# Gated attention block with windowed and dilated heads in split fp16

A Trainium2 kernel in Tile, and a series of changes to it. Each change is traced through the code, then its result is given.

The kernel normalises `x`, keeps it as an fp16 high and low part in `XH` and `XL`, and runs 14 attention units of eight pairs each, followed by a tail that computes merge gates, branch products and the output product. Each large product uses fp16 halves: ScalarE writes the scaled high part, VectorE the remainder, and TensorE accumulates into PSUM. Work is emitted through `at`, which puts a call on a heap with a time, and `until`, which pops every call whose time has come; the times therefore fix the order in which instructions are written. Results that must outlive their SBUF space go to DRAM tiles such as `mgd`, `ytd` and `xsd` by DMAs issued from `nc.sync`. Tile derives the semaphores and slot waits, so what remains for the code is that every write is emitted before the reads that need it, and that every tile's readers are emitted early enough for its slot or its pool to be handed on.

## The inputs

The reference program's inputs, by name, type and shape:

~~~text
x: float32 [1, 2048, 1024]
norm_gain: float32 [1, 1024]
w_in: float32 [1, 1024, 8448]
q_norm_a: float32 [1, 64]
k_norm_a: float32 [1, 64]
q_norm_b: float32 [1, 64]
k_norm_b: float32 [1, 64]
sink_a: float32 [1, 8]
rel_bias: float32 [32, 32]
w_branch_a: float32 [1, 512, 1024]
w_branch_b: float32 [1, 512, 1024]
b_merge: float32 [1, 2, 1024]
w_out: float32 [1, 1024, 1024]
~~~

## The kernel

This version passes the check below. Parts that the changes do not touch are left out, as marked.

~~~python
from contextlib import ExitStack
import heapq
import numpy as np
import concourse.bass as bass
import concourse.tile as tile
from concourse import mybir
from concourse.masks import make_identity
F32 = mybir.dt.float32
F16 = mybir.dt.float16
I32 = mybir.dt.int32
AF = mybir.ActivationFunctionType
OP = mybir.AluOpType
AX = mybir.AxisListType
PSUM = bass.MemoryType.PSUM
DRAM = bass.MemoryType.DRAM
S = 2048
D = 1024
NT = S // 128
NCH = D // 128
HD = 64
EPS = 1e-6
DIL = (1, 4, 16)
QKE = 2.0 ** -22
PSC = 2.0 ** 14
VSC = 2.0 ** -20
SX = 2.0 ** 10
SE = S + 256
DCS = (3, 1, 5, 0, 4, 2)
BCS = (0, 4, 1, 5, 2, 6, 3, 7)
def unit_order():
    us = [("A", 0, 0)]
    for p in range(4):
        us.append(("B", p, 1))
        if p == 0:
            us.append(("A", 1, 0))
        us.append(("B", p, 2))
        us.append(("B", p, 0))
    return us
UNITS = unit_order()
NU = len(UNITS)
NPAIR = 8 * NU
V_ONES = 0.309
EVAC = (0.015, 0.023, 0.099)
NORM = (0.028, 0.113, 0.32, 0.626, 0.713, 0.904, 0.962, 1.026, 1.16)
LS = 2.887
LAGS = {'A': (-0.223, 0.015, 0.019, 0.144, 0.268, 0.319, 0.448), 'B': (-0.156, -0.129, 0.042, 0.183, 0.195, 0.386, 0.525)}
LV = {'A': 1.129, 'B': 1.704}
OUT = 0.007
B_LAST = 0.763
DRAIN = 0.8
A_MERGE = (0.109, 0.212, 0.51, 0.69, 1.43, 0.749)
B_MERGE = (-0.037, 0.152, 0.424, 0.471, 0.751, 1.068)
Y_PART = (-0.097, 0.483, 0.656, 0.953, 1.115)
GATE = (-0.128, -0.047, 0.168)
W_STEP = (0.12, 0.47, 1.879, 0.445, 4.347, 0.146, 0.342)
W_MAX = (3.762, 3.936)
G_PREP = (5.906, 6.685, 7.13, 7.702, 7.791, 7.85, 7.961)
N_PREP = (6.311, 7.15, 7.753)
B_GAP = (0.248, 0.154, 0.237)
Y_MAX = (0.22, 0.766, 0.839)
X_SQ = (5.098, 1.401, 9.779, 2.051)
X_CH = (9.3, 2.65, 1.024, 0.955, 1.155, 1.305)
X_ST = (1.3, 0.179)
X_G = (7.5, 15.282, 45.87)
X_GP = (2.1, 5.694, 7.094, 7.694, 8.894, 10.194)
X_W = (14.0, 38.0, 48.0, 1.1, 4.8, 5.2, 6.3, 0.6, 50.255)
X_WARM = (24, 16, 16, 16, 12)
S_STEP = (0.121, 0.232)
X_JOB = (11.346, 18.815, 36.347, 48.945, 53.354, 65.134, 72.97, 79.944)
S_AHEAD = 106.0
X_TH = (0.8, 2.173, 3.5)
T_Y = (2.0, 0.828, 1.796, 1.5, 2.961, 27.803, -3.575, 0.945, 2.687, 1.6, 2.398)
T_P = ((0, 0.12, 0.03), (1, 2.435, 27.0), (2, 40.0, 64.0), (3, 75.819, 100.053), (4, 111.811, 133.755))
T_O = ((0, 20.0, 29.204), (1, 51.187, 68.0), (2, 79.998, 104.0), (3, 172.288, 179.97))
T_G = (139.235, 156.834, 149.333, 155.724)
T_S = (2.0, 11.0, 0.85, 1.387, 0.75, 1.48, 1.48, 1.3, 3.264)
T_SX = (0.07, 0.05)
T_H = (142.0, 2.0, 0.02)
T_GATE = (0.1, 0.1, 0.9, 1.0, 1.0)
T_W = (0.3, 5.531, 1.1, 9.0, 0.9, 15.5, 16.5, 16.718, 0.9, 0.8)
T_B = (20.021, 6.3, 1.384, 0.952)
T_BR = (7.0, 0.95, 20.0, 9.16, 30.284)
T_A = (0.382, 0.004, 1.805, 0.8, 1.073)
T_M = (16.603, 14.087, 2.0, 2.0, 1.075)
T_OUT = (0.1, 0.1, 1.431, 2.0)
FILLS = ((2, None, (2, 2, 4, 5)), (3, 0, (8, 9, 10, 12)), (4, 1, (17, 18, 20, 21)), (5, 2, (24, 25, 26, 28)), (6, 3, (32, 35, 37, 38)), (7, 4, (40, 41, 42, 44)), (9, 6, (57, 59, 60, 61)), (10, 7, (64, 65, 66, 68)), (11, 10, (88, 89, 90, 92)), (8, 13, (116, 116, 118, 118)))
XT_BUFS = 14
KQ_BUFS = 3
VT_BUFS = 12
PT_BUFS = 4
N_BIAS_A = 384
N_BIAS_B = 256
def block_kernel(tc, x, w_units, w_gate, w_mrg, w_brn, w_out, w_bra, gain, qkg, sink, bias_a, bias_b, b_merge, out):
    nc = tc.nc
    V = nc.vector
    A = nc.scalar
    G = nc.gpsimd
    T = nc.tensor
    es = ExitStack()
    cst = es.enter_context(tc.tile_pool(name="cst", bufs=1))
    xs = ExitStack()
    xp = xs.enter_context(tc.tile_pool(name="xp", bufs=1, side="right"))
    wp = es.enter_context(tc.tile_pool(name="wp", bufs=2))
    us = es.enter_context(tc.tile_pool(name="us", bufs=1))
    sx = es.enter_context(tc.tile_pool(name="sx", bufs=1))
    main = ExitStack()
    sm = main.enter_context(tc.tile_pool(name="sm", bufs=4))
    ubuf = us.tile([128, 192], F32, name="ubuf")
    ucount = [0]
    def ucol():
        ucount[0] += 1
        return ubuf[:, ucount[0] - 1:ucount[0]]
    dr = es.enter_context(tc.tile_pool(name="dr", bufs=1, space=DRAM))
    done = set()
    idf = cst.tile([128, 128], F32, name="idf")
    make_identity(nc, idf[:])
    ones = cst.tile([128, 128], F32, name="ones")
    V.memset(ones[:], 1.0)
    XH = xp.tile([128, NCH, SE], F16, name="XH")
    XL = xp.tile([128, NCH, SE], F16, name="XL")
    gn = cst.tile([128, NCH], F32, name="gn")
    def pow2(mx, name):
        m = sm.tile([128, 1], F32, name="pw_m")
        V.tensor_scalar(m[:], mx, 2.0 ** -14, None, OP.max)
        p = sm.tile([128, 1], F32, name="pw_p")
        V.tensor_scalar(p[:].bitcast(I32), m[:].bitcast(I32), 0x7F800000, None, OP.bitwise_and)
        r = sm.tile([128, 1], F32, name="pw_r")
# ... lines 128 to 134 left out
    def raw_tile():
        return wp.tile([128, NCH, 384], F32, name="wraw", bufs=1)
    def w_load(u, parts=(0, 1, 2, 3)):
        if u not in wtiles:
            wtiles[u] = [raw_tile()]
        raw = wtiles[u][0]
        src, n = (w_units[u], 384) if u < NU else (w_mrg[u - NU], 256)
        for i in parts:
            nc.sync.dma_start(out=raw[:, 2 * i:2 * i + 2, :n], in_=src[:, 2 * i:2 * i + 2, :])
    def gains(raw, c0, n):
        v = raw[:, c0:c0 + 2, :n]
        G.tensor_tensor(v, v, gn[:, c0:c0 + 2].unsqueeze(2).to_broadcast([128, 2, n]), OP.mult)
    def w_gain(u, i):
        gains(wtiles[u][0], 2 * i, 384 if u < NU else 256)
    held = [False, True]
    def norm_sum(sq, n=4):
# ... lines 151 to 156 left out
    def norm_pow(ps):
        held[0] = False
        m = sm.tile([128, 1], F32, name="wm1")
        V.tensor_reduce(m[:], ps, AX.X, OP.add)
        V.tensor_scalar(m[:], m[:], 2.0 ** -28, None, OP.max)
        p = sm.tile([128, 1], F32, name="pw_p")
        V.tensor_scalar(p[:].bitcast(I32), m[:].bitcast(I32), -0.5, float(0x5F3759DF), OP.mult, OP.add)
        V.tensor_scalar(p[:].bitcast(I32), p[:].bitcast(I32), 0x7F800000, None, OP.bitwise_and)
        s = ucol()
        inv = ucol()
        V.tensor_scalar(s[:], p[:], 2.0 ** 14, None, OP.mult)
        V.reciprocal(inv[:], s[:])
        return s, inv
    def w_square(u, i):
        raw = wtiles[u][0]
        if i == 0:
            wtiles[u] += [wp.tile([128, NCH, 384], F16, name="wh"), wp.tile([128, NCH, 384], F16, name="wl"),
                          sm.tile([128, 4], F32, name="wsq")]
        n = 384 if u < NU else 256
        c = slice(2 * i, 2 * i + 2)
        A.activation(wtiles[u][2][:, c, :n], raw[:, c, :n], AF.Square, accum_out=wtiles[u][3][:, i:i + 1])
# ... lines 178 to 182 left out
    def w_pow(u):
        raw, wh, wl, ps = wtiles[u]
        s, inv = norm_pow(ps)
        wtiles[u] = [raw, s, inv, wh, wl]
    def w_cols(u, i):
        return 384 if u < NU else 128 if u > NU and i < 2 else 256
    def w_hi(u, i):
        n = w_cols(u, i)
        raw, s, inv, wh, wl = wtiles[u]
        c = slice(2 * i, 2 * i + 2)
        A.activation(wh[:, c, :n], raw[:, c, :n], AF.Copy, scale=s[:])
    def w_lo(u, i):
        n = w_cols(u, i)
        raw, s, inv, wh, wl = wtiles[u]
        c = slice(2 * i, 2 * i + 2)
        V.scalar_tensor_tensor(wl[:, c, :n], raw[:, c, :n], s[:], wh[:, c, :n], OP.mult, OP.subtract)
        if i == 3:
            done.add(("w", u))
    def w_scale(u):
        for i in range(4):
# ... lines 203 to 206 left out
    def w_split(u):
        for i in range(4):
            w_hi(u, i)
            w_lo(u, i)
    def rs_guess(a, n):
        y = sm.tile([128, 10], F32, name="rs_y")
        V.tensor_scalar(y[:, :n].bitcast(I32), a.bitcast(I32), -0.5, float(0x5F3759DF), OP.mult, OP.add)
        return y[:, :n]
    def rs_newton(a, yv, r, n, pool):
        t = sm.tile([128, 10], F32, name="rs_t")
# ... lines 217 to 227 left out
    zd = [dr.tile([2, S, 132], F32, name=f"zd{p}") for p in range(4)]
    ytd = [dr.tile([128, S], F32, name=f"ytd{c}") for c in range(8)]
    gtd = [dr.tile([128, S], F32, name=f"gtd{c}") for c in range(8)]
    mgd = {k: dr.tile([128, S], F32, name=f"mgd{k}") for k in range(16)}
    xsd = [dr.tile([128, 4, 2, 4, 512], F16, name=f"xsd{k}") for k in range(2)]
    ymx = us.tile([128, 32], F32, name="ymx")
    ys, yi = {}, {}
    gp = main.enter_context(tc.tile_pool(name="gp", bufs=1))
    pj_p = main.enter_context(tc.tile_pool(name="pj", bufs=2, space=PSUM))
    s_p = main.enter_context(tc.tile_pool(name="sp", bufs=4, space=PSUM))
    pt_p = main.enter_context(tc.tile_pool(name="pt", bufs=1, space=PSUM))
    norm_bank = [lambda: pt_p.tile([128, 512], F32, name="pt")]
    pv_p = main.enter_context(tc.tile_pool(name="pv", bufs=1, space=PSUM))
    order = ExitStack()
    order.enter_context(tc.manual_schedule())
    def tproj(ps, wh, wl, c0, q, nch=NCH, XHt=XH, XLt=XL, ch0=0):
        for f in tproj_list(ps, wh, wl, c0, q, nch, XHt, XLt, ch0):
            f()
# ... lines 246 to 256 left out
    def g_load(c, raw=None, parts=(0, 1)):
        if raw is None:
            raw = sp0.tile([128, NCH, 128], F32, name="graw", bufs=2)[:]
# ... lines 260 to 262 left out
    def g_gain(c, i):
        v = gw[c][0][:, 4 * i:4 * i + 4, :]
        G.tensor_tensor(v, v, gn[:, 4 * i:4 * i + 4].unsqueeze(2).to_broadcast([128, 4, 128]), OP.mult)
    def g_square(c):
        pool = gp if c > 1 else sp0
        bufs = 1 if c > 1 else 2
        gh = pool.tile([128, NCH, 128], F16, name="gh", bufs=bufs)
        gl = pool.tile([128, NCH, 128], F16, name="gl", bufs=bufs)
        sq = sm.tile([128, 1], F32, name="gsq")
# ... lines 272 to 284 left out
    def g_hi(c):
        gh, gl, ih, raw, s = gw[c]
        A.activation(gh[:], raw, AF.Copy, scale=s[:])
    def g_lo(c):
        gh, gl, ih, raw, s = gw[c]
        V.scalar_tensor_tensor(gl[:], raw, s[:], gh[:], OP.mult, OP.subtract)
        done.add(("g", c))
    def g_step(c, q):
# ... lines 293 to 295 left out
        ps = pj_p.tile([128, 512], F32, name="pj")
        return tproj_list(ps, gh, gl, 0, q), gate_steps(ps, c, q, ih, m)
    def gate_steps(ps, c, q, ih, m):
        th = []
        def tanh():
            th.append(gp.tile([128, 512], F32, name="yo", bufs=3))
# ... lines 302 to 306 left out
        def gate():
            if m is None:
                V.scalar_tensor_tensor(th[0][:], th[0][:], 1.0, ps[:], OP.add, OP.mult)
        def store():
            d = gtd[c] if m is None else mgd[m]
            nc.sync.dma_start(out=d[:, 512 * q:512 * q + 512], in_=th[0][:])
            done.add(("gt", c, q))
        return tanh, gate, store
    heap, seq = [], [0]
    def at(t, f, *args):
        seq[0] += 1
        heapq.heappush(heap, (t, seq[0], f, args))
    now = [0.0]
    def until(t):
        while heap and heap[0][0] <= t:
            now[0], _, f, args = heapq.heappop(heap)
            f(*args)
# ... lines 324 to 334 left out
    sp0 = st.enter_context(tc.tile_pool(name="sp0", bufs=1))
    qg = sp0.tile([128, 4, HD], F32, name="qg")
    snk = cst.tile([128, 8], F32, name="snk")
    nsnk = cst.tile([128, 8], F32, name="nsnk")
    bmt = cst.tile([128, 16], F32, name="bmt")
    GT, ISIG, NSIG = [], [], []
    bmh = cst.tile([128, 16], F32, name="bmh")
    xts, xss, xps = {}, {}, {}
    def x_load(t):
        xts[t] = sp0.tile([128, D], F32, name="xt", bufs=XT_BUFS)
        nc.sync.dma_start(out=xts[t][:], in_=x[128 * t:128 * t + 128, :])
    def small_loads():
        nc.sync.dma_start(out=qg[:], in_=qkg.broadcast_to([128, 4, HD]))
        nc.sync.dma_start(out=snk[:], in_=sink.broadcast_to([128, 8]))
        nc.sync.dma_start(out=bmt[:], in_=b_merge)
    def small_scales():
        V.tensor_scalar(nsnk[:], snk[:], -1.0, None, OP.mult)
        V.tensor_scalar(bmh[:], bmt[:], 0.5, None, OP.mult)
    groups = {0: (0, 1), 1: (0, 1), 2: (2, 3), 3: (2, 3)}
    groups.update((t, tuple(range(t - t % 4, t - t % 4 + 4))) for t in range(4, NT))
    def x_square(t):
        g = groups[t]
        if t == g[0]:
            xss[g] = [sm.tile([128, 4], F32, name="xss")]
        jk = sp0.tile([128, D], F16, name="jk")
        A.activation(jk[:], xts[t][:], AF.Square, accum_out=xss[g][0][:, t - g[0]:t - g[0] + 1])
    def x_stats(g):
        ss = xss[g][0][:, :len(g)]
        V.tensor_scalar(ss, ss, 1.0 / (D * SX * SX), EPS / (SX * SX), OP.mult, OP.add)
        xss[g] = [ss, rs_guess(ss, len(g))]
    def x_newton(g):
        ss, y = xss[g]
        xss[g] = sm.tile([128, 4], F32, name="xr")
        rs_newton(ss, y, xss[g][:, :len(g)], len(g), len(g) > 2)
    def x_scale(t):
        i = t - groups[t][0]
        V.tensor_scalar(xts[t][:], xts[t][:], xss[groups[t]][:, i:i + 1], None, OP.mult)
    def x_turn(t, h):
        xps[t, h] = ps = s_p.tile([128, 4, 128], F32, name="s")
# ... lines 374 to 376 left out
    def x_hi(t, h):
        A.activation(XH[:, 4 * h:4 * h + 4, 128 * t:128 * t + 128], xps[t, h][:], AF.Copy)
    def x_lo(t, h):
        ts = slice(128 * t, 128 * t + 128)
        V.tensor_tensor(XL[:, 4 * h:4 * h + 4, ts], xps[t, h][:], XH[:, 4 * h:4 * h + 4, ts], OP.subtract)
        done.add(("x", t, h))
    def x_again(t, X):
        G.tensor_copy(X[:, :, S + 128 * t:S + 128 * t + 128], X[:, :, 128 * t:128 * t + 128])
    def head_gain(b):
        g = cst.tile([128, HD], F32, name=f"g{b}")
        V.scalar_tensor_tensor(g[:], qg[:, 2 * b, :], -(HD ** -0.5), qg[:, 2 * b + 1, :], OP.mult, OP.mult)
        m = sm.tile([128, 1], F32, name="gm")
# ... lines 389 to 398 left out
    def warm(n):
        ps = pv_p.tile([128, 512], F32, name="pv")
# ... lines 401 to 409 left out
    def scale_time(t):
        return X_CH[0] + X_CH[1] * t
    def ready_time(t):
        return scale_time(t) + sum(X_CH[2:])
# ... lines 414 to 466 left out
    wk = main.enter_context(tc.tile_pool(name="wk", bufs=2, reuse_waits="tile"))
    bp = main.enter_context(tc.tile_pool(name="bp", bufs=1, reuse_waits="tile"))
    def xclass(X, g, r):
        return X[:].rearrange("p c (j d) -> p c d j", d=DIL[g])[:, :, r, :]
    class Unit:
        def __init__(self, u):
# ... lines 473 to 486 left out
            if self.kind == "A" or self.g == 0:
                self.nm = us.tile([128, NT, self.nq], F32, name=f"nm{self.kind}", bufs=2)
        def scales(self):
            s, inv = wtiles[self.u][1:3]
            sig = sm.tile([128, 1], F32, name="sig")
# ... lines 492 to 498 left out
        def bias_load(self):
            big = self.u % 2 == 0
            b = bp.tile([128, 4, N_BIAS_A] if big else [128, 4, 128], F32, name=f"b{self.u % 2}")
# ... lines 502 to 507 left out
        def bias_scale(self):
            V.tensor_scalar(self.bias[:], self.bias[:], NSIG[self.br][:], None, OP.mult)
    def drain(t):
        return min(t, NPAIR + 1 + DRAIN * (t - NPAIR - 1))
    def subset(X, g, r, c, aligned):
        o = 128 * c if aligned else (128 * c or S // DIL[g]) - 64
        return xclass((XH, XL)[X], g, r)[:, :, o:o + 128]
    class Pair:
        def __init__(self, un, subsets):
            self.un, self.subsets = un, subsets
            self.nh = un.nq + un.nk
            self.ps, self.vt = {}, {}
        def matmuls(self, i):
            un, (r, c) = self.un, self.subsets[i]
            self.ps[i] = ps = pj_p.tile([128, 512], F32, name="pj")
# ... lines 523 to 539 left out
        def evac_qk(self, i):
            if i == 0:
                self.rw = wk.tile([128, 640], F32, name="rw")
            n = self.nh * HD
            A.activation(self.rw[:, n * i:n * i + n], self.ps[i][:, :n], AF.Copy)
        def v_ones(self, i):
            un, nv = self.un, self.un.nv
            if un.shift and self.subsets[i][1] == 0:
                vt = wk.tile([128, 2, 130], F16, name="vw", bufs=4)
            else:
                vt = wk.tile([128, 2, 130], F16, name="vt", bufs=VT_BUFS)
# ... lines 551 to 563 left out
        def square(self):
            n = 2 * self.nh * HD
            w = self.nw = 4 if self.un.kind == "B" else 6
            sp = wk.tile([128, 2 * 2 * 6 * HD], F16, name="spl")
# ... lines 568 to 570 left out
        def stats(self):
            n = 2 * self.nh
            ss = sm.tile([128, 10], F32, name="qss")
# ... lines 574 to 576 left out
        def newton(self):
            n = 2 * self.nh
            self.rr = sm.tile([128, 10], F32, name="qr")
            rs_newton(*self.ss, self.rr[:, :n], n, True)
        def scale(self):
            n = 2 * self.nh
            q = self.rw[:, :n * HD].rearrange("p (h e) -> p h e", e=HD)
            V.tensor_tensor(q, q, self.rr[:, :n].unsqueeze(2).to_broadcast([128, n, HD]), OP.mult)
# ... lines 585 to 590 left out
        def hi(self):
            n = 2 * self.nh
            self.q = self.rw[:, :n * HD].rearrange("p (s h e) -> p s h e", s=2, e=HD)
            A.activation(self.sp[:, :, 0, :self.nh, :], self.q, AF.Copy)
        def lo(self):
            sp, nh = self.sp, self.nh
            V.tensor_tensor(sp[:, :, 1, :nh, :], self.q, sp[:, :, 0, :nh, :], OP.subtract)
# ... lines 598 to 601 left out
        def turn(self):
            un, nw = self.un, self.nw
            def turned(out, i, rows=slice(0, 128)):
                nc.sync.dma_start_transpose(out=out, in_=self.sp[rows, i].rearrange("p a b c -> p (a b c)"))
            if not un.shift:
                t = wk.tile([128, 2048], F16, name="kq", bufs=KQ_BUFS)[:, :256 * nw].rearrange("p (a b) -> p a b", a=nw)
# ... lines 608 to 611 left out
            for i, (r, c) in enumerate(self.subsets):
                m, b = divmod(un.n * r + c, 4)
                if b == 0:
                    un.kt[m] = wk.tile([128, 2048], F16, name="kq", bufs=KQ_BUFS)[:].rearrange("p (a b) -> p a b", a=4)
                    if c == 0 and un.n > 4:
                        un.ke = wk.tile([128, 4, 128], F16, name="kqe", bufs=1)
# ... lines 618 to 625 left out
    class Item:
# ... lines 627 to 654 left out
        def room(self):
            un, W, w = self.un, self.W, self.width
            pr = wk.tile([128, 768], F32, name="pr")
# ... lines 658 to 702 left out
        def maxima(self):
            un, W = self.un, self.W
            if not (un.kind == "A" or un.g == 0):
                self.z = wk.tile([128, 2, 66], F32, name="z", bufs=6)
# ... lines 707 to 715 left out
        def hi(self):
            n = 2 * len(self.segs)
            self.sp = wk.tile([128, 1536], F16, name="p2", bufs=3)[:, :256 * n]
            A.activation(self.sp[:, :128 * n], self.pr, AF.Copy, scale=PSC)
        def lo(self):
            n = 2 * len(self.segs)
            V.scalar_tensor_tensor(self.sp[:, 128 * n:], self.pr, PSC, self.sp[:, :128 * n], OP.mult, OP.subtract)
        def turn(self):
            n = 2 * len(self.segs)
            pt = wk.tile([128, 1536], F16, name="pt16", bufs=PT_BUFS)[:, :256 * n]
# ... lines 726 to 728 left out
        def values(self):
            un, n = self.un, len(self.segs)
            self.po = pv_p.tile([128, 2, 72], F32, name="pv")
# ... lines 732 to 737 left out
        def z_load(self):
            un, q = self.un, self.i // 2
            assert all(("z", un.idx, g, r, i) in done for g in (1, 2) for r in range(DIL[g]) for i in range(16 // DIL[g]))
            un.t[q] = zz = wk.tile([128, 3, 2, 2, 66], F32, name="zz")
# ... lines 742 to 745 left out
        def out(self, T0):
            un = self.un
            if un.kind == "A":
                q, b = divmod(self.i, 4)
                if q not in un.t:
                    un.t[q] = wk.tile([128, 4, 4, 66], F32, name="zz")
# ... lines 752 to 768 left out
    def logits(items):
        banks, c0 = None, 0
        for it in items:
            if banks is None or c0 + it.W > 512:
                banks, c0 = [s_p.tile([128, 512], F32, name="s") for _ in range(2)], 0
            it.logits(banks, c0)
            c0 += it.W
    class YPart:
        def __init__(self, chunk, q, y):
            self.chunk, self.q, self.y = chunk, q, y
        def load(self):
            assert ("gt", self.chunk, self.q) in done
            self.o = gp.tile([128, 512], F32, name="yo", bufs=3)
# ... lines 782 to 787 left out
        def turn(self):
# ... lines 789 to 791 left out
            self.ps = pt_p.tile([128, 512], F32, name="pt")
# ... lines 793 to 798 left out
        def top(self):
            k = 4 * self.chunk + self.q
            V.tensor_reduce(ymx[:, k:k + 1], self.o[:], AX.X, OP.max, apply_absolute_value=True)
        def store(self):
            nc.sync.dma_start(out=ytd[self.chunk][:, 512 * self.q:512 * self.q + 512], in_=self.o[:])
        def max1(self):
            self.m = sm.tile([128, 1], F32, name="ym")
# ... lines 806 to 812 left out
        def max3(self):
            ys[self.chunk], yi[self.chunk] = norm_pow(self.m)
    def a_merge(t, un, za, q):
# ... lines 816 to 818 left out
        n2, e1, e2 = (sm.tile(sh, F32, name=f"am_{k}", bufs=2) for k in "nef")
        sd = sm.tile(sh, F32, name="am_sd", bufs=2)
# ... lines 821 to 824 left out
        def exps():
            A.activation(e1[:], e1[:], AF.Exp)
            A.activation(e2[:], e2[:], AF.Exp)
# ... lines 828 to 832 left out
        def product(c):
            y = wk.tile([128, 4, 2, HD], F32, name="ya")
# ... lines 835 to 841 left out
    def b_merge_q(t, un, zz, q):
# ... lines 843 to 847 left out
        mn, sd = (sm.tile(s1, F32, name=f"bm_{k}", bufs=2) for k in "ns")
        e, ed = (sm.tile([128, 3, 2, 2], F32, name=f"bm_{k}", bufs=2) for k in "ed")
        def collect():
            G.tensor_copy(zz[:, 0, :, :, 65], un.nm[:, 2 * q:2 * q + 2, :])
        def exponents():
            V.tensor_tensor(mn[:], nm[:, 0], nm[:, 1], OP.min)
            V.tensor_tensor(mn[:], mn[:], nm[:, 2], OP.min)
            V.tensor_tensor(e[:], mn[:].unsqueeze(1).to_broadcast([128, 3, 2, 2]), nm, OP.subtract)
        def exps():
            A.activation(e[:], e[:], AF.Exp)
# ... lines 858 to 868 left out
        def sums():
            if q % 2 == 0:
                un.y = wk.tile([128, 4, 128], F32, name="ya")
# ... lines 872 to 874 left out
            if q % 2:
                YPart(4 + j, q // 2, un.y).plan(t + B_MERGE[5] * (B_LAST if t > NPAIR + 1 else 1))
        for d, f in zip(B_MERGE, (collect, exponents, exps, factors, products, sums)):
            at(t + d * (B_LAST if t > NPAIR + 1 else 1), f)
    psq = us.tile([128, 16], F32, name="psq")
    pre = {}
    def window(u):
        v = raw_tile()[:].rearrange("p a b -> p (a b)")
        pre[u] = v[:, :1024].rearrange("p (a b) -> p a b", b=128), v[:, 1024:]
    def piece_load(u, k, j):
        c = slice(512 * j, 512 * j + 512)
        h, i = divmod(k - 4, 2)
        nc.sync.dma_start(out=pre[u][1][:, c], in_=w_bra[k, :, c] if k < 4 else w_out[h, :, 4 * i + j, :])
    def piece_square(u, k, half):
        v = pre[u][1][:, 1024 * half:1024 * half + 1024]
        A.activation(v, v, AF.Square, accum_out=psq[:, 2 * k + half:2 * k + half + 1])
    scales = {}
    def piece_sum():
        scales[0] = norm_sum(psq[:], 16)
        return scales[0] is not None
    def piece_pow():
        for k in range(3):
            scales["abo"[k]] = norm_pow(scales[0][:, (0, 4, 8)[k]:(4, 8, 16)[k]])
    imh = ucol()
    def mg_step(q, k):
        ps = pj_p.tile([128, 512], F32, name="pj")
        assert ("w", NU) in done
        return tproj_list(ps, wtiles[NU][3], wtiles[NU][4], 128 * k, q), gate_steps(ps, None, q, imh, 2 * DCS[0] + k)
    def s_tiles():
        return [sx.tile([128, 8, 512], F16, name=f"sx{k}") for k in range(2)]
    def s_job(t, s, c):
# ... lines 906 to 908 left out
        def whole(v, ch, tok):
            V.tensor_tensor(v, XH[:, ch, tok:tok + 512], XL[:, ch, tok:tok + 512], OP.add)
        def hi(v, i):
            A.activation(half[:, 2 * i, :], v, AF.Copy, scale=0.25)
        def lo(v, i):
            V.scalar_tensor_tensor(half[:, 2 * i + 1, :], v, 0.25, half[:, 2 * i, :], OP.mult, OP.subtract)
            at(now[0] + S_STEP[1], store, i)
        def store(i):
            nc.sync.dma_start(out=xsd[s][:, i, :, c, :], in_=half[:, 2 * i:2 * i + 2, :])
            done.add(("xs", s, i, c))
        steps = ((whole, v1, c, 1024 + o), (whole, v2, c + 4, 1024 + o), (V.tensor_tensor, v2, v1, v2, OP.add), (hi, v2, 0),
                 (whole, v3, c, o), (V.tensor_tensor, v1, v3, v1, OP.subtract), (lo, v2, 0), (hi, v1, 2),
                 (V.tensor_tensor, v3, v2, v3, OP.subtract), (hi, v3, 1), (whole, v4, c + 4, o), (lo, v1, 2),
                 (V.tensor_tensor, v4, v4, v3, OP.subtract), (hi, v4, 3), (lo, v3, 1), (lo, v4, 3))
        for k, (f, *args) in enumerate(steps):
            at(t + S_STEP[0] * k, f, *args)
    for k, t in enumerate(X_JOB):
        at(t, s_job, t, k // 4, k % 4)
    sums, sset = [None] * 4, {}
    def s_load(s, i):
        assert all(("xs", s, i, c) in done for c in range(4))
        for c, v in sums[i]:
            for k in range(2):
                src = xsd[s][:, i, k, c, :]
                nc.sync.dma_start(out=v[k], in_=src.rearrange("p o (a b) -> p (o a) b", b=256) if c == slice(3, 4) else src)
        sset[i] = s
    def s_ahead():
        for i, v in enumerate(s_tiles()):
            sums[i] = [(slice(0, 4), [v[:, 4 * k:4 * k + 4, :] for k in range(2)])]
            s_load(0, i)
    at(S_AHEAD, s_ahead)
    ws, fill = {}, {}
    for u in range(NU + 1):
        t = 8 * u
        steps = [(t + W_STEP[0] + B_GAP[0] * i, w_load, u + 1, (i,)) for i in range(4)]
        for i in range(4):
            steps += [(t + W_STEP[2] - W_STEP[6] + W_STEP[3] * i, w_gain, u + 1, i),
                      (t + W_STEP[2] + W_STEP[3] * i, w_square, u + 1, i),
                      (t + W_STEP[4] + W_STEP[3] * i, w_hi, u + 1, i),
                      (t + W_STEP[4] + W_STEP[5] + W_STEP[3] * i, w_lo, u + 1, i)]
        chain(steps + [(t + d, f, u + 1) for d, f in zip(W_MAX, (w_sum, w_pow))])
    for c, u, slots in FILLS:
        for q, k in enumerate(slots):
            fill.setdefault(k, []).append((g_step, c, q))
        if c == 2:
            continue
        t = 8 * u
        at(t + G_PREP[0] - .01, window, u)
        for i in range(2):
            at(t + G_PREP[0] + B_GAP[1] * i, lambda u=u, c=c, i=i: g_load(c, pre[u][0], (i,)))
        chain([(t + G_PREP[1] + .1 * i, g_gain, c, i) for i in range(2)]
              + [(t + d, f, c) for d, f in zip(G_PREP[2:], (g_square, g_sum, g_pow, g_hi, g_lo))])
    for k in range(8):
        u = 3 + k
        t = 8 * u
        if all(w != u for _, w, _ in FILLS):
            at(t + G_PREP[0] - .01, window, u)
        for j in range(4):
            at(t + N_PREP[0] + B_GAP[2] * j, piece_load, u, k, j)
        for half in range(2):
            at(t + N_PREP[1 + half], piece_square, u, k, half)
    chain([(98.0, piece_sum), (98.3, piece_pow)])
    for q in range(4):
# ... lines 972 to 974 left out
    while t < NPAIR or heap or any(k >= t for k in fill):
        u, j = divmod(t, 8)
        steps = [(f, args) for f, *args in fill.pop(t, [])]
        if u < NU:
            if j == 0:
                un = Unit(u)
# ... lines 981 to 1021 left out
    sm = es.enter_context(tc.tile_pool(name="sms", bufs=2))
    fin = ExitStack()
    ps_p = fin.enter_context(tc.tile_pool(name="fps", bufs=8, space=PSUM))
    held[1] = False
    norm_bank[0] = lambda: ps_p.tile([128, 512], F32, name="fps")
    wtp = fin.enter_context(tc.tile_pool(name="wt", bufs=1))
    wt = [wtp.tile([128, 7, 4, 512], F16, name=f"wt{k}") for k in range(2)]
    f1s = ExitStack()
    y0 = f1s.enter_context(tc.tile_pool(name="y0", bufs=1))
    yq = f1s.enter_context(tc.tile_pool(name="yq", bufs=4))
    f1 = ExitStack()
    fg = f1.enter_context(tc.tile_pool(name="f1", bufs=2))
    YS = {}
# ... lines 1035 to 1044 left out
    def y_load(c, q):
        ygs[c, q] = ypool[0][0].tile([128, 512], F32, name=ypool[0][2], bufs=ypool[0][1])[:]
        nc.sync.dma_start(out=ygs[c, q], in_=ytd[c][:, 512 * q:512 * q + 512])
    def y_hi(c, q):
        A.activation(YS[q][0][:, c, :], ygs[c, q], AF.Copy, scale=ys[c][:])
    def y_lo(c, q):
        V.scalar_tensor_tensor(YS[q][1][:, c, :], ygs[c, q], ys[c][:], YS[q][0][:, c, :], OP.mult, OP.subtract)
        done.add(("y", c, q))
# ... lines 1053 to 1090 left out
    mtd = [dr.tile([4, 128, 7, 4, 2, 128], F16, name=f"mtd{k}") for k in range(2)]
    bw, ms = {}, {}
    def split(hi, lo, v, scale):
        return (lambda: A.activation(hi, v, AF.Copy, scale=scale[:]),
                lambda: V.scalar_tensor_tensor(lo, v, scale[:], hi, OP.mult, OP.subtract))
    def b_load(j):
        if j < 3:
            rv = y0.tile([128, 4, 512], F32, name=f"Y0{1 - j % 2}")[:]
# ... lines 1099 to 1104 left out
    def b_blocks(t0, j):
        b11, b12, b21, b22 = (bw["out", j][:, k, :] for k in range(4))
        sub = {0: (b11, b12, b11), 1: (b12, b22, b12), 3: (b22, b22, b11), 5: (b21, b21, b22)}
        for i, (b, v) in enumerate(((B11, b11), (B22, b22), (B21, b21), (T1, b11), (T3, b12), (T2, b22), (N4, b21))):
            hi, lo = split(wt[0][:, b, j, :], wt[1][:, b, j, :], v, so4)
            at(t0 + T_B[2] * i, hi)
            at(t0 + T_B[2] * i + T_B[3], lambda lo=lo, b=b: (lo(), done.add(("b", j, b))))
            if i in sub:
                at(t0 + T_B[2] * i + T_B[3] + .05, lambda o=sub[i]: V.tensor_tensor(*o, OP.subtract))
    def br_load(i):
        raw = raw_tile()
# ... lines 1116 to 1120 left out
    def br_tiles(i):
        n = 384 if i < 2 else 256
        bw[i] += [wp.tile([128, NCH, n], F16, name=k) if i < 2 else f2b.tile([128, NCH, n], F16, name=k, bufs=1)
                                   for k in ("wh", "wl")]
    def br_split(i, c):
        raw, wh, wl = bw[i]
        A.activation(wh[:, c, :], raw[:, c, :], AF.Copy, scale=rho[c][:])
        V.scalar_tensor_tensor(wl[:, c, :], raw[:, c, :], rho[c][:], wh[:, c, :], OP.mult, OP.subtract)
        if c == 7:
            done.add(("br", i))
    def br_prep(t, i):
        at(t, br_load, i)
        for c in range(8):
            at(t + T_BR[0] + T_BR[1] * c, br_split, i, c)
    ims = {}
    def prep(t, u):
        sq = [(t + T_W[0], w_load, u), (t + T_W[5], w_sum, u), (t + T_W[6], w_pow, u)]
        for i in range(4):
            sq += [(t + T_W[1] + T_W[2] * i, w_gain, u, i), (t + T_W[3] + T_W[4] * i, w_square, u, i),
                   (t + T_W[7] + T_W[8] * i, w_hi, u, i), (t + T_W[7] + T_W[8] * i + T_W[9], w_lo, u, i)]
        chain(sq)
    sidx = {S1: 0, S2: 1, S3: 2, S4: 3}
    def xblock(b, c, s):
        if b in sidx:
            assert sset[sidx[b]] == s
            i = sidx[b]
            if i == 3 and c == 3:
                return sums[3][1][1]
            return [v[:, c, :] for v in sums[i][0][1]]
# ... lines 1150 to 1152 left out
    def w_sums(t, n):
        u = NU + 1 + n
        def begin():
            assert ("w", u) in done
            raw, s, inv, wh, wl = wtiles[u]
            q4 = ucol()
            V.tensor_scalar(q4[:], s[:], 0.25, None, OP.mult)
            n4 = [XH[:, 4 * (n % 2):4 * (n % 2) + 4, S + 128 * i:S + 128 * i + 128] for i in range(2)]
            b11, b12, b21, b22 = (raw[:, 4 * i:4 * i + 4, 128 * j:128 * j + 128] for i in range(2) for j in range(2))
            o1, o3, o2, o4 = b11, b12, b22, b21
            if n == 0:
                tmp = y0.tile([128, 4, 512], F32, name="Y01")
                o1, o3, o2, o4 = (tmp[:, i, :].rearrange("p (a b) -> p a b", b=128) for i in range(4))
            for k, (b, o, x, y) in enumerate(((T1, o1, b12, b11), (T3, o3, b22, b12), (T2, o2, b22, o1), (N4, o4, b21, o2))):
                h, l = ([w[:, 4 * k:4 * k + 4, 256:384] for w in (wh, wl)] if k < 2 else
                        [w[:, 0:4, 128:256] for w in (wh, wl)] if k == 2 else n4)
                tw[n, b] = h, l
                def low(h=h, l=l, o=o, b=b):
                    V.scalar_tensor_tensor(l, o, q4[:], h, OP.mult, OP.subtract)
                    done.add(("tw", n, b))
                at(now[0] + min(T_S[3], 0.72 if n == 0 else 9.0) * k, lambda o=o, x=x, y=y: V.tensor_tensor(o, x, y, OP.subtract))
                at(now[0] + T_S[3] * k + T_S[4], lambda h=h, o=o, q4=q4: A.activation(h, o, AF.Copy, scale=q4[:]))
                at(now[0] + T_S[3] * k + T_S[5], low)
        at(t, begin)
    def gate_group(n, s, then=None):
        dc, u = DCS[n + 1], NU + 1 + n
        raw, _, inv, wh, wl = wtiles[u]
        if n not in ims:
            ims[n] = ucol()
            V.tensor_scalar(ims[n][:], inv[:], 0.5 / SX, None, OP.mult)
        def tile_():
            return fg.tile([128, 512], F32, name="fg", bufs=7)[:]
        def weight(bl, ch):
            if bl in (T1, T2, T3, N4):
                assert ("tw", n, bl) in done
                return [w[:, ch, :] for w in tw[n, bl]]
            i, j = {B11: (0, 0), B21: (4, 0), B22: (4, 1)}[bl]
# ... lines 1190 to 1198 left out
        def copy(o, ps, scale):
            A.activation(o, ps[:], AF.Copy, scale=scale)
        def plus(o, ps, v, scale):
            V.scalar_tensor_tensor(o, ps[:], scale, v, OP.mult, OP.add)
        def add(o, x, y):
            G.tensor_tensor(o, x, y, OP.add)
        def gate(o, v, k, q, late):
            at(now[0] + late, lambda: A.activation(o, v, AF.Tanh, bias=bmh[:, 8 * k + dc:8 * k + dc + 1], scale=ims[n][:]))
            at(now[0] + late + T_S[6], lambda: nc.sync.dma_start(out=mgd[2 * dc + k][:, 512 * (q + s):512 * (q + s) + 512], in_=o))
        def two(ps):
            d = tile_()
            plus(d, ps, a, 1.0)
            gate(d, d, 0, 0, T_S[8])
        steps = ((A11, B11, lambda ps: copy(a, ps, 1.0)), (A12, B21, two), (S1, T1, lambda ps: copy(b, ps, 16.0)),
                 (S2, T2, lambda ps: (plus(c, ps, a, 16.0), add(a, b, c))),
                 (S3, T3, lambda ps: (plus(c, ps, c, 16.0), add(b, b, c), gate(b, b, 1, 2, T_S[7]))),
                 (S4, B22, lambda ps: (plus(a, ps, a, 4.0), gate(a, a, 1, 0, T_S[8]))),
                 (A22, N4, lambda ps: (plus(c, ps, c, 4.0), gate(c, c, 0, 2, T_S[8]))))
        for k, (x, bl, f) in enumerate(steps):
            if k == 0:
# ... lines 1219 to 1221 left out
            ps = ps_p.tile([128, 512], F32, name="fps")
            e = job(2.6, products(ps, x, bl))
            at(e + T_GATE[0], f, ps)
            if then is not None and x in sidx:
                at(e + T_SX[1], s_load, then, sidx[x])
            yield
    t = clock[0]
    for n, b, d in T_P:
        w_sums(t + d, n)
        if n:
            prep(t + b, NU + 1 + n)
    sums[2] = [(slice(0, 4), [w[:, 0:4, 3, :] for w in wt])]
    sums[3] = [(slice(0, 3), [w[:, 4:7, 3, :] for w in wt]), (slice(3, 4), [XL[:, 2 * k:2 * k + 2, S:S + 256] for k in range(2)])]
    for i in (2, 3):
        at(t + T_SX[0] + .01 * i, s_load, 0, i)
    for j, b, d in T_O:
        at(t + b, b_load, j)
        at(t + d, b_blocks, t + d, j)
    at(t + T_G[0], br_load, 0)
    at(t + T_G[1] - .1, br_tiles, 0)
    for c in range(8):
        at(t + T_G[1] + .95 * c, br_split, 0, c)
    def y_ahead(c):
        ygs[c, 2] = yq.tile([128, 512], F32, name="yq")[:]
        nc.sync.dma_start(out=ygs[c, 2], in_=ytd[c][:, 1024:1536])
    for c in range(4):
        at(t + T_H[0] + T_H[1] * c, y_ahead, c)
    def y_tiles():
        YS[0] = [y0.tile([128, 8, 512], F16, name=f"Y0{k}") for k in range(2)]
    at(t + T_G[2], y_tiles)
    y_part(t + T_G[3], 0, 2, 0.9)
    pairs = [(n, s) for n in range(5) for s in ((0, 1) if n % 2 == 0 else (1, 0))]
    runs = [gate_group(n, s, 1 - s if i % 2 == 0 else None) for i, (n, s) in enumerate(pairs)]
    for _ in range(2):
        next(runs[0])
# ... lines 1257 to 1261 left out
    until(clock[0] + T_GATE[0] + T_S[6] + max(T_S[7:9]) + .1)
    f1.close()
    xs.close()
    f2b = f1s.enter_context(tc.tile_pool(name="f2b", bufs=2))
    rs = ExitStack()
    f2 = rs.enter_context(tc.tile_pool(name="f2", bufs=2, side="right"))
    yp = rs.enter_context(tc.tile_pool(name="yp", bufs=1, side="right"))
    rs2 = ExitStack()
    yp2 = rs2.enter_context(tc.tile_pool(name="yp2", bufs=1, side="right"))
    yp3 = rs2.enter_context(tc.tile_pool(name="yp3", bufs=1, side="right"))
    ypool[0] = yp3, 5, "yg"
    for q, pool in ((1, yp), (2, yp2)):
        YS[q] = [pool.tile([128, 8, 512], F16, name=f"Y{q}{k}") for k in range(2)]
    gates, kept = {}, {}
    def a_blocks(t0, ch, qp):
        a11, a21, a12, a22 = kept[ch, qp], kept[ch, qp + 2], kept[ch + 4, qp], kept[ch + 4, qp + 2]
        t = f2.tile([128, 512], F32, name="ms", bufs=1)[:]
        def store(mm, b):
            nc.sync.dma_start(out=mtd[qp][:, :, b, ch].rearrange("g p k t -> p g (k t)"),
                              in_=mm[:].rearrange("p g k t -> p g (k t)"))
            done.add(("m", qp, ch, b))
        def put(b, v):
            mm = f2.tile([128, 4, 2, 128], F16, name="mm", bufs=4)
# ... lines 1285 to 1287 left out
            lo()
            at(now[0] + T_A[4], store, mm, b)
            yield
        V.tensor_tensor(t, a21, a22, OP.add)
        after = {1: (a21, a11, a21, OP.subtract), 2: (t, t, a11, OP.subtract), 4: (a12, a12, t, OP.subtract)}
        for i, (b, v) in enumerate(((A11, a11), (S1, t), (A22, a22), (A12, a12), (S3, a21), (S2, t), (S4, a12))):
            b0 = t0 + T_A[1] + T_A[2] * i
            def begin(i=i, b=b, v=v, b0=b0):
                p = put(b, v)
                next(p)
                at(b0 + T_A[3], next, p)
                if i in after:
                    o, x, y, op = after[i]
                    at(b0 + T_A[3] + .05, lambda: V.tensor_tensor(o, x, y, op))
            at(b0, begin)
    def m_load(pool, g, bufs):
        assert all(("m", g // 4, ch, b) in done for ch in range(4) for b in range(7))
        ms[g] = pool.tile([128, 7, 4, 2, 128], F16, name="M", bufs=bufs)
        nc.sync.dma_start(out=ms[g][:], in_=mtd[g // 4][g % 4])
    def gate_load(dc, q):
        for k in range(2):
            gates[dc, q, k] = g = (f2.tile([128, 512], F32, name="kp", bufs=9) if k == 0 else
                                   f2b.tile([128, 512], F32, name="fg1", bufs=3))
            nc.sync.dma_start(out=g[:], in_=mgd[2 * dc + k][:, 512 * q:512 * q + 512])
    def branch_pair(i, dc, q):
        set_, col = (i // 3, i % 3) if i < 6 else (2, i - 6)
        assert ("br", set_) in done and all(("y", c, q) in done for c in range(8))
        for k in range(2):
            ps = ps_p.tile([128, 512], F32, name="fps")
            def product(ps=ps, k=k):
                g = gates[dc, q, k]
                V.scalar_tensor_tensor(g[:], g[:], 1.0, ps[:], OP.add, OP.mult)
            e = job(2.6, tproj_list(ps, *bw[set_][1:3], 128 * col, 0, 4, YS[q][0], YS[q][1], 4 * k))
            at(e + T_GATE[1], product)
        def merge():
            m = gates[dc, q, 0]
# ... lines 1324 to 1337 left out
    for k, (i, q) in enumerate(steps):
# ... lines 1339 to 1349 left out
        if k == 13:
            YS[3] = [y0.tile([128, 8, 512], F16, name=f"Y0{j}") for j in range(2)]
            y_part(clock[0] + T_Y[6], 3, 4, loaded=4)
        if k == 15:
            until(clock[0])
            rs2.close()
            mp_ = rs.enter_context(tc.tile_pool(name="mp", bufs=1, side="right"))
# ... lines 1357 to 1360 left out
    f3 = fin.enter_context(tc.tile_pool(name="f3", bufs=2))
    xr = {}
    def x_load2(g):
        for i in range(2):
            for h in range(2):
                xr[g, i, h] = f3.tile([128, 512], F32, name=f"xr{i}{h}")
# ... lines 1367 to 1376 left out
    def group(g):
        assert all(("b", j, b) in done for j in range(4) for b in range(7))
        x11, x12, x21, x22 = (xr[g, i, h] for i in range(2) for h in range(2))
        p1, u2 = (wp.tile([128, 512], F32, name=k) for k in ("wh", "wl"))
        p5, u3 = (f3.tile([128, 512], F32, name=f"pr{i}", bufs=1) for i in range(2))
        def copy(p, ps):
            A.activation(p[:], ps[:], AF.Copy, scale=i_o[:])
        def plus(o, ps, v):
            V.scalar_tensor_tensor(o[:], ps[:], i_o[:], v[:], OP.mult, OP.add)
        def add(o, v):
            G.tensor_tensor(o[:], o[:], v[:], OP.add)
        def store(i, h):
            nc.sync.dma_start(out=out[128 * g + 1024 * i:128 * g + 1024 * i + 128, 512 * h:512 * h + 512],
                              in_=xr[g, i, h][:])
# ... lines 1391 to 1401 left out
        for x1, x2, f in later:
            if g == 7 and x2 == N4:
                for h in range(2):
                    ps = ps_p.tile([128, 512], F32, name="fps")
                    at(job(1.3, product_list(ps, x1, x2, ms[g], slice(256 * h, 256 * h + 256))) + .01, last, h, ps[:, :256])
                continue
            ps = ps_p.tile([128, 512], F32, name="fps")
# ... lines 1409 to 1429 left out
def _bias_index(width, half, stride):
    q = np.arange(128)[:, None]
    rel = np.arange(width)[None, :] - (width - 128) // 2 - q
    return np.where(np.abs(rel) <= half, _t5_bucket(rel * stride), 32)
# ... lines 1434 to 1439 left out
def _rows(w):
    return w.reshape(-1, 128, w.shape[1]).transpose(1, 0, 2)
# ... lines 1442 to 1464 left out
_INS = ["x", "w_units", "w_gate", "w_mrg", "w_brn", "w_out", "w_bra", "gain", "qkg", "sink", "bias_a", "bias_b", "b_merge"]
def kernel(**inputs):
# ... lines 1467 to 1470 left out
    for name, a in zip(_INS, _layout(**{k: np.asarray(v) for k, v in inputs.items()})):
        a = np.ascontiguousarray(a)
        arrays[f"in_{name}_dram"] = a
        args.append(nc.dram_tensor(f"in_{name}_dram", a.shape, mybir.dt.from_np(a.dtype), kind="ExternalInput").ap())
    args.append(nc.dram_tensor("out_0_dram", (S, D), F32, kind="ExternalOutput").ap())
# ... lines 1476 to 1480 left out
~~~

## The check

Each version is built for the chip and then run in the instruction-level simulator with its race detector on. The run must end, and the outputs must be finite and agree with the reference within bounds. A version can fail by a data race (a PSUM bank conflict among them), a semaphore race, a deadlock, NaN or inf, wrong values, a read of memory that it has not written, or a refusal by the build. The simulator fills memory that was never written with NaN and refuses most reads of bytes that still belong to an earlier tile. Tile gives a tile its slot at its first write; tiles of one tag take their slots in the order in which the code first writes them, while other ready work may be reordered; a deadlock over slots is found when the kernel is built.

## Change 1, to the kernel above

This one passes the check and is taken as given; some later changes start from it.

~~~diff
--- before.py
+++ after.py
@@ -39,25 +39,25 @@
 UNITS = unit_order()
 NU = len(UNITS)
 NPAIR = 8 * NU
-V_ONES = 0.309
-EVAC = (0.015, 0.023, 0.099)
-NORM = (0.028, 0.113, 0.32, 0.626, 0.713, 0.904, 0.962, 1.026, 1.16)
+V_ONES = 0.077
+EVAC = (0.015, 0.025, 0.099)
+NORM = (0.028, 0.136, 0.32, 0.626, 0.744, 0.904, 0.962, 1.033, 1.118)
 LS = 2.887
-LAGS = {'A': (-0.223, 0.015, 0.019, 0.144, 0.268, 0.319, 0.448), 'B': (-0.156, -0.129, 0.042, 0.183, 0.195, 0.386, 0.525)}
-LV = {'A': 1.129, 'B': 1.704}
+LAGS = {'A': (-0.21, 0.002, 0.019, 0.144, 0.276, 0.337, 0.417), 'B': (-0.156, -0.001, 0.042, 0.169, 0.19, 0.379, 0.525)}
+LV = {'A': 1.111, 'B': 1.829}
 OUT = 0.007
 B_LAST = 0.763
 DRAIN = 0.8
-A_MERGE = (0.109, 0.212, 0.51, 0.69, 1.43, 0.749)
-B_MERGE = (-0.037, 0.152, 0.424, 0.471, 0.751, 1.068)
-Y_PART = (-0.097, 0.483, 0.656, 0.953, 1.115)
-GATE = (-0.128, -0.047, 0.168)
-W_STEP = (0.12, 0.47, 1.879, 0.445, 4.347, 0.146, 0.342)
-W_MAX = (3.762, 3.936)
-G_PREP = (5.906, 6.685, 7.13, 7.702, 7.791, 7.85, 7.961)
-N_PREP = (6.311, 7.15, 7.753)
-B_GAP = (0.248, 0.154, 0.237)
-Y_MAX = (0.22, 0.766, 0.839)
+A_MERGE = (0.085, 0.258, 0.51, 0.671, 1.503, 0.761)
+B_MERGE = (-0.037, 0.133, 0.333, 0.507, 0.665, 1.053)
+Y_PART = (-0.097, 0.483, 0.709, 0.893, 0.943)
+GATE = (-0.123, -0.064, 0.329)
+W_STEP = (0.1, 0.465, 1.9, 0.445, 4.197, 0.146, 0.342)
+W_MAX = (3.762, 3.892)
+G_PREP = (5.907, 6.882, 7.102, 7.671, 7.712, 7.812, 7.942)
+N_PREP = (6.3, 7.15, 7.753)
+B_GAP = (0.25, 0.138, 0.231)
+Y_MAX = (0.026, 0.815, 0.839)
 X_SQ = (5.098, 1.401, 9.779, 2.051)
 X_CH = (9.3, 2.65, 1.024, 0.955, 1.155, 1.305)
 X_ST = (1.3, 0.179)
@@ -65,23 +65,23 @@
 X_GP = (2.1, 5.694, 7.094, 7.694, 8.894, 10.194)
 X_W = (14.0, 38.0, 48.0, 1.1, 4.8, 5.2, 6.3, 0.6, 50.255)
 X_WARM = (24, 16, 16, 16, 12)
-S_STEP = (0.121, 0.232)
-X_JOB = (11.346, 18.815, 36.347, 48.945, 53.354, 65.134, 72.97, 79.944)
+X_S = (0.12, 0.1)
+X_ST0 = (12.0, 22.0, 32.0, 42.0, 52.0, 62.0, 72.0, 82.0)
 S_AHEAD = 106.0
 X_TH = (0.8, 2.173, 3.5)
-T_Y = (2.0, 0.828, 1.796, 1.5, 2.961, 27.803, -3.575, 0.945, 2.687, 1.6, 2.398)
-T_P = ((0, 0.12, 0.03), (1, 2.435, 27.0), (2, 40.0, 64.0), (3, 75.819, 100.053), (4, 111.811, 133.755))
-T_O = ((0, 20.0, 29.204), (1, 51.187, 68.0), (2, 79.998, 104.0), (3, 172.288, 179.97))
-T_G = (139.235, 156.834, 149.333, 155.724)
-T_S = (2.0, 11.0, 0.85, 1.387, 0.75, 1.48, 1.48, 1.3, 3.264)
-T_SX = (0.07, 0.05)
+T_Y = (2.0, 0.8, 1.6, 1.5, 4.0, 26.0, 0.5, 1.3, 2.1, 1.6, 2.0)
+T_P = ((0, 0.0, 0.03), (1, 3.0, 27.0), (2, 40.0, 64.0), (3, 76.0, 100.0), (4, 112.0, 136.0))
+T_O = ((0, 20.0, 30.0), (1, 50.0, 68.0), (2, 80.0, 104.0), (3, 172.0, 180.0))
+T_G = (130.5, 162.0, 163.2, 165.0)
+T_S = (2.0, 11.0, 0.85, 1.6, 0.75, 1.5, 0.9, 1.3, 0.8)
+T_SX = (0.1, 0.05)
 T_H = (142.0, 2.0, 0.02)
 T_GATE = (0.1, 0.1, 0.9, 1.0, 1.0)
-T_W = (0.3, 5.531, 1.1, 9.0, 0.9, 15.5, 16.5, 16.718, 0.9, 0.8)
-T_B = (20.021, 6.3, 1.384, 0.952)
-T_BR = (7.0, 0.95, 20.0, 9.16, 30.284)
-T_A = (0.382, 0.004, 1.805, 0.8, 1.073)
-T_M = (16.603, 14.087, 2.0, 2.0, 1.075)
+T_W = (0.3, 5.5, 1.1, 8.5, 0.9, 15.5, 16.5, 18.0, 0.9, 0.8)
+T_B = (20.0, 6.5, 1.55, 0.8)
+T_BR = (7.0, 0.95, 20.0, 9.0, 34.0)
+T_A = (0.3, 0.2, 1.5, 0.8, 1.2)
+T_M = (16.0, 14.0, 2.0, 2.0, 1.0)
 T_OUT = (0.1, 0.1, 1.431, 2.0)
 FILLS = ((2, None, (2, 2, 4, 5)), (3, 0, (8, 9, 10, 12)), (4, 1, (17, 18, 20, 21)), (5, 2, (24, 25, 26, 28)), (6, 3, (32, 35, 37, 38)), (7, 4, (40, 41, 42, 44)), (9, 6, (57, 59, 60, 61)), (10, 7, (64, 65, 66, 68)), (11, 10, (88, 89, 90, 92)), (8, 13, (116, 116, 118, 118)))
 XT_BUFS = 14
@@ -184,15 +184,13 @@
         raw, wh, wl, ps = wtiles[u]
         s, inv = norm_pow(ps)
         wtiles[u] = [raw, s, inv, wh, wl]
-    def w_cols(u, i):
-        return 384 if u < NU else 128 if u > NU and i < 2 else 256
     def w_hi(u, i):
-        n = w_cols(u, i)
+        n = 384 if u < NU else 256
         raw, s, inv, wh, wl = wtiles[u]
         c = slice(2 * i, 2 * i + 2)
         A.activation(wh[:, c, :n], raw[:, c, :n], AF.Copy, scale=s[:])
     def w_lo(u, i):
-        n = w_cols(u, i)
+        n = 384 if u < NU else 256
         raw, s, inv, wh, wl = wtiles[u]
         c = slice(2 * i, 2 * i + 2)
         V.scalar_tensor_tensor(wl[:, c, :n], raw[:, c, :n], s[:], wh[:, c, :n], OP.mult, OP.subtract)
@@ -912,7 +910,7 @@
             A.activation(half[:, 2 * i, :], v, AF.Copy, scale=0.25)
         def lo(v, i):
             V.scalar_tensor_tensor(half[:, 2 * i + 1, :], v, 0.25, half[:, 2 * i, :], OP.mult, OP.subtract)
-            at(now[0] + S_STEP[1], store, i)
+            at(now[0] + X_S[1], store, i)
         def store(i):
             nc.sync.dma_start(out=xsd[s][:, i, :, c, :], in_=half[:, 2 * i:2 * i + 2, :])
             done.add(("xs", s, i, c))
@@ -921,8 +919,8 @@
                  (V.tensor_tensor, v3, v2, v3, OP.subtract), (hi, v3, 1), (whole, v4, c + 4, o), (lo, v1, 2),
                  (V.tensor_tensor, v4, v4, v3, OP.subtract), (hi, v4, 3), (lo, v3, 1), (lo, v4, 3))
         for k, (f, *args) in enumerate(steps):
-            at(t + S_STEP[0] * k, f, *args)
-    for k, t in enumerate(X_JOB):
+            at(t + X_S[0] * k, f, *args)
+    for k, t in enumerate(X_ST0):
         at(t, s_job, t, k // 4, k % 4)
     sums, sset = [None] * 4, {}
     def s_load(s, i):
@@ -1153,7 +1151,6 @@
     def w_sums(t, n):
         u = NU + 1 + n
         def begin():
-            assert ("w", u) in done
             raw, s, inv, wh, wl = wtiles[u]
             q4 = ucol()
             V.tensor_scalar(q4[:], s[:], 0.25, None, OP.mult)
@@ -1170,7 +1167,7 @@
                 def low(h=h, l=l, o=o, b=b):
                     V.scalar_tensor_tensor(l, o, q4[:], h, OP.mult, OP.subtract)
                     done.add(("tw", n, b))
-                at(now[0] + min(T_S[3], 0.72 if n == 0 else 9.0) * k, lambda o=o, x=x, y=y: V.tensor_tensor(o, x, y, OP.subtract))
+                at(now[0] + (T_S[3] if n else .72) * k, lambda o=o, x=x, y=y: V.tensor_tensor(o, x, y, OP.subtract))
                 at(now[0] + T_S[3] * k + T_S[4], lambda h=h, o=o, q4=q4: A.activation(h, o, AF.Copy, scale=q4[:]))
                 at(now[0] + T_S[3] * k + T_S[5], low)
         at(t, begin)
~~~

## Change 2, on top of change 1

~~~diff
--- before.py
+++ after.py
@@ -65,14 +65,14 @@
 X_GP = (2.1, 5.694, 7.094, 7.694, 8.894, 10.194)
 X_W = (14.0, 38.0, 48.0, 1.1, 4.8, 5.2, 6.3, 0.6, 50.255)
 X_WARM = (24, 16, 16, 16, 12)
-X_S = (0.12, 0.1)
-X_ST0 = (12.0, 22.0, 32.0, 42.0, 52.0, 62.0, 72.0, 82.0)
+S_STEP = (0.12, 0.1)
+X_JOB = (12.0, 22.0, 32.0, 42.0, 52.0, 62.0, 72.0, 82.0)
 S_AHEAD = 106.0
 X_TH = (0.8, 2.173, 3.5)
 T_Y = (2.0, 0.8, 1.6, 1.5, 4.0, 26.0, 0.5, 1.3, 2.1, 1.6, 2.0)
 T_P = ((0, 0.0, 0.03), (1, 3.0, 27.0), (2, 40.0, 64.0), (3, 76.0, 100.0), (4, 112.0, 136.0))
 T_O = ((0, 20.0, 30.0), (1, 50.0, 68.0), (2, 80.0, 104.0), (3, 172.0, 180.0))
-T_G = (130.5, 162.0, 163.2, 165.0)
+T_G = (130.5, 162.0, 150.0, 160.0)
 T_S = (2.0, 11.0, 0.85, 1.6, 0.75, 1.5, 0.9, 1.3, 0.8)
 T_SX = (0.1, 0.05)
 T_H = (142.0, 2.0, 0.02)
@@ -184,13 +184,15 @@
         raw, wh, wl, ps = wtiles[u]
         s, inv = norm_pow(ps)
         wtiles[u] = [raw, s, inv, wh, wl]
+    def w_cols(u, i):
+        return 384 if u < NU else 128 if u > NU and i < 2 else 256
     def w_hi(u, i):
-        n = 384 if u < NU else 256
+        n = w_cols(u, i)
         raw, s, inv, wh, wl = wtiles[u]
         c = slice(2 * i, 2 * i + 2)
         A.activation(wh[:, c, :n], raw[:, c, :n], AF.Copy, scale=s[:])
     def w_lo(u, i):
-        n = 384 if u < NU else 256
+        n = w_cols(u, i)
         raw, s, inv, wh, wl = wtiles[u]
         c = slice(2 * i, 2 * i + 2)
         V.scalar_tensor_tensor(wl[:, c, :n], raw[:, c, :n], s[:], wh[:, c, :n], OP.mult, OP.subtract)
@@ -910,7 +912,7 @@
             A.activation(half[:, 2 * i, :], v, AF.Copy, scale=0.25)
         def lo(v, i):
             V.scalar_tensor_tensor(half[:, 2 * i + 1, :], v, 0.25, half[:, 2 * i, :], OP.mult, OP.subtract)
-            at(now[0] + X_S[1], store, i)
+            at(now[0] + S_STEP[1], store, i)
         def store(i):
             nc.sync.dma_start(out=xsd[s][:, i, :, c, :], in_=half[:, 2 * i:2 * i + 2, :])
             done.add(("xs", s, i, c))
@@ -919,8 +921,8 @@
                  (V.tensor_tensor, v3, v2, v3, OP.subtract), (hi, v3, 1), (whole, v4, c + 4, o), (lo, v1, 2),
                  (V.tensor_tensor, v4, v4, v3, OP.subtract), (hi, v4, 3), (lo, v3, 1), (lo, v4, 3))
         for k, (f, *args) in enumerate(steps):
-            at(t + X_S[0] * k, f, *args)
-    for k, t in enumerate(X_ST0):
+            at(t + S_STEP[0] * k, f, *args)
+    for k, t in enumerate(X_JOB):
         at(t, s_job, t, k // 4, k % 4)
     sums, sset = [None] * 4, {}
     def s_load(s, i):
~~~

It renames two constants, moves `y_tiles` and the following `y_part` earlier through `T_G`, and restores `w_cols`, which limits some splits to 128 columns. Two things are to be checked: whether every `wh` and `wl` column that `weight` or `mg_step` returns is written before its matmul, and whether the earlier tiles tagged `Y00` and `Y01` are finished with when `y_part` first writes `YS[0]`.

`NU` is 14, and `w_cols` gives 128 only where `u > NU and i < 2`: chunks 0 to 3 of units 15 to 19. `mg_step` reads `wtiles[NU]`, whose width stays 256 in all chunks. The steps of `gate_group` ask for B11, B21, B22, T1, T2, T3 and N4, never B12. B11 is columns 0 to 127 of chunks 0 to 3, B21 and B22 are columns 0 to 255 of chunks 4 to 7, all still split. T1 and T3 sit in columns 256 to 383 and T2 in columns 128 to 255 of chunks 0 to 3; `w_sums` writes them, and `assert ("tw", n, bl) in done` guards their use.

`y0` has one buffer per tag. `Y01` holds `tmp`, last read at 0.03 + 4.8 + 1.5 = 6.33, then `b_load(0)` from 20, last read at 30 + 9.3 + 0.8 = 40.1, then `b_load(2)` from 80, last read at 114.1. `Y00` holds `b_load(1)` from 50, last read at 78.1. `y_tiles` at 150.0 only names the new tiles; `y_hi` first writes them from a `y_part` based at 160.0. Every earlier reader is already emitted, so the slot wait ends.

Verdict: it passes the check.

Result: the version passed the check.

## Change 3, on top of change 2

~~~diff
--- before.py
+++ after.py
@@ -184,15 +184,13 @@
         raw, wh, wl, ps = wtiles[u]
         s, inv = norm_pow(ps)
         wtiles[u] = [raw, s, inv, wh, wl]
-    def w_cols(u, i):
-        return 384 if u < NU else 128 if u > NU and i < 2 else 256
     def w_hi(u, i):
-        n = w_cols(u, i)
+        n = 384 if u < NU else 256
         raw, s, inv, wh, wl = wtiles[u]
         c = slice(2 * i, 2 * i + 2)
         A.activation(wh[:, c, :n], raw[:, c, :n], AF.Copy, scale=s[:])
     def w_lo(u, i):
-        n = w_cols(u, i)
+        n = 384 if u < NU else 256
         raw, s, inv, wh, wl = wtiles[u]
         c = slice(2 * i, 2 * i + 2)
         V.scalar_tensor_tensor(wl[:, c, :n], raw[:, c, :n], s[:], wh[:, c, :n], OP.mult, OP.subtract)
~~~

It removes `w_cols`, so `w_hi` and `w_lo` split 256 columns of every chunk pair of the merge weights. Two things are to be checked: whether these writes to columns 128 to 255 of chunks 0 to 3 in `wh` and `wl` precede the `T2` writes of `w_sums`, and whether `raw` still holds the scaled-from weights there when both functions read it.

`NU` is 14, so only units 15 to 19 with `i` of 0 or 1 change: their splits now also write columns 128 to 255 of chunks 0 to 3. In `prep` the last `w_lo` stands at 18.0 + 2.7 + 0.8 = 21.5 after `b`: 24.5, 61.5, 97.5 and 133.5 for `n` = 1 to 4. `begin` stands at 27, 64, 100 and 136, and T2, being `k` = 2, writes `h` 3.95 later and `l` 4.7 later. Unit 15 is split in the main loop, which empties the heap before the tail. The wider writes come first, T2 then covers the whole region, and Tile orders the two writers. No matmul reads between them, since no step asks for B12.

`w_load` and `w_gain` handle 256 columns of `raw` for these units, so columns 128 to 255 hold scaled weights. The first in-place subtraction is emitted by `begin`, after both readers; for `n` = 0 the results go to `tmp` and leave `raw` alone. The calls and their times are unchanged, only widths grow, so the `wraw` slot has the same last reader and the order of slots is unaltered.

Verdict: it passes the check.

Result: the version passed the check.

## Change 4, on top of change 1

~~~diff
--- before.py
+++ after.py
@@ -184,13 +184,15 @@
         raw, wh, wl, ps = wtiles[u]
         s, inv = norm_pow(ps)
         wtiles[u] = [raw, s, inv, wh, wl]
+    def w_cols(u, i):
+        return 384 if u < NU else 128 if u > NU and i < 2 else 256
     def w_hi(u, i):
-        n = 384 if u < NU else 256
+        n = w_cols(u, i)
         raw, s, inv, wh, wl = wtiles[u]
         c = slice(2 * i, 2 * i + 2)
         A.activation(wh[:, c, :n], raw[:, c, :n], AF.Copy, scale=s[:])
     def w_lo(u, i):
-        n = 384 if u < NU else 256
+        n = w_cols(u, i)
         raw, s, inv, wh, wl = wtiles[u]
         c = slice(2 * i, 2 * i + 2)
         V.scalar_tensor_tensor(wl[:, c, :n], raw[:, c, :n], s[:], wh[:, c, :n], OP.mult, OP.subtract)
@@ -1256,7 +1258,7 @@
     for g in runs:
         for _ in g:
             pass
-    until(clock[0] + T_GATE[0] + T_S[6] + max(T_S[7:9]) + .1)
+    until(clock[0] + T_GATE[4] + .1)
     f1.close()
     xs.close()
     f2b = f1s.enter_context(tc.tile_pool(name="f2b", bufs=2))
~~~

It restores `w_cols`, which limits some merge-weight splits to 128 columns, and bounds the `until` before `f1.close()` by `T_GATE[4]` instead of `T_GATE[0]`, `T_S[6]` and `T_S[7:9]`. Two things are to be checked: whether every `wh` and `wl` column that `weight` returns has been written, and whether the last `gate` tanh and its store to `mgd` are issued before `f1.close()`.

`w_cols` returns 128 only for units 15 to 19 with `i < 2`. The blocks that `weight` serves are B11 in columns 0 to 127, B21 and B22 in chunks 4 to 7 with 256 columns split, and T1, T2, T3 and N4, which `w_sums` writes and the `("tw", n, bl)` assertion guards. No column is read unsplit.

The last run is `n` = 4, `s` = 1, and its last step calls `gate(c, c, 0, 2, T_S[8])`. With e the end of that job, held in `clock[0]`, the step runs at e + 0.1, the tanh at e + 0.9, and the store to `mgd[4]` at e + 0.1 + 0.8 + 0.9 = e + 1.8. The new `until` reaches e + 1.1 and pops only entries with `heap[0][0] <= t`. The store is still on the heap when `f1.close()` runs.

`f2b` opens next on the side that `f1` left. `f1` held seven `fg` slots of 2 KiB per partition, `c` in one. That space can pass on only when `c` is released; the release waits for the store that reads `c`; the store is emitted behind the handover. The circle closes when the kernel is built: a deadlock.

Verdict: it deadlocks.

Result: the version deadlocked.

~~~text
DeadlockException: Deadlock detected!
  line 1475, in kernel: with tile.TileContext(nc, schedule_with_timeline_sim=True) as tc:
~~~
